# A change to a kernel

A Trainium2 kernel in raw Bass. Each change is traced through the code before it is run; then its result is given, and at the end why.

## The inputs

From the reference program:

~~~python
D_MODEL = 1024
BATCH = 1
SEQ = 256
DEPTH = 1
PLE_DIM = 256
D_FF = 2816
FFN_RES_WEIGHT = 0.5
NORM_EPS = 1e-6
Q_BLOCK = 128
MLA_HEADS = 8
MLA_NOPE = 64
MLA_ROPE = 32
MLA_QK = MLA_NOPE + MLA_ROPE
MLA_V = 64
Q_LORA = 384
KV_LORA = 256
ROPE_BASE = 10000.0
SB_HEADS = 8
SB_HEAD_DIM = 64
SB_WIDTH = SB_HEADS * SB_HEAD_DIM
MLA_WIDTH = MLA_HEADS * MLA_V
COL_CQ = Q_LORA
COL_CKV = KV_LORA
COL_KROPE = MLA_ROPE
COL_SB = 3 * SB_WIDTH
COL_GATES = 2 * D_MODEL
IN_COLS = COL_CQ + COL_CKV + COL_KROPE + COL_SB + COL_GATES
SPLITS = list(np.cumsum([COL_CQ, COL_CKV, COL_KROPE, COL_SB])[:])
CHUNK = 64
EPS = 1e-6
N_HEADS = 16
N_KV_HEADS = 4
HEAD_DIM = 64
ROPE_DIM = HEAD_DIM // 4
ROPE_THETA = 500000.0
IDX_HEADS = 8
IDX_DIM = 64
TOPK_MAX = 256
SSD_D_INNER = 2 * D_MODEL
SSD_HEAD_DIM = 64
SSD_HEADS = SSD_D_INNER // SSD_HEAD_DIM
SSD_GROUPS = 4
SSD_STATE = 128
SSD_CONV = 4
SSD_XBC = SSD_D_INNER + 2 * SSD_GROUPS * SSD_STATE
N_EXPERT_GROUPS = 4
EXPERTS_PER_GROUP = 8
def setup_inputs(seed=0):
    out = dict(first_inputs(seed))
    for name, value in second_inputs(seed + 1).items():
        if name != "x":
            out[name + "_2"] = value
    return out
def setup_inputs(seed=0):
    import zlib
    import numpy as np
    out = dict(_drawn_inputs(seed))
    spreads = {}
    factors = {'ffn1_norm': 2.852,
     'mix_norm': 2.894,
     'q_latent_norm': 5.7,
     'kv_latent_norm': 4.305,
     'q_head_norm': 6.384,
     'k_head_norm': 5.091,
     'ffn2_norm': 3.634,
     'ple_norm': 45.32,
     'q_norm_2': 41.453,
     'k_norm_2': 45.699,
     'idx_k_norm_2': 15.123,
     'conv_b_2': 3.037,
     'ssd_norm_2': 26.608,
     'b_route_group_2': 31.72,
     'b_route_expert_2': 32.536,
     'd_skip_2': 2.889,
     'ffn_norm_2': 8.0}
    for name, (base, spread) in spreads.items():
        noise = np.random.default_rng([zlib.crc32(name.encode()), seed]).standard_normal(out[name].shape)
        drawn = base * np.exp(spread * noise) if base else spread * noise
        out[name] = __import__('jax').numpy.asarray(drawn.astype(out[name].dtype))
    for name, factor in factors.items():
        out[name] = (out[name] * factor).astype(out[name].dtype)
    return out
~~~

## The kernel

This version passes the check below. Parts that the changes do not touch are left out, as marked.

~~~python
from contextlib import ExitStack
import numpy as np
import concourse.bass as bass
from concourse import mybir
ALU = mybir.AluOpType
ACT = mybir.ActivationFunctionType
F32 = mybir.dt.float32
F32R = mybir.dt.float32r
I32 = mybir.dt.int32
AX = mybir.AxisListType.X
P = 128
T = 256
NT = T // P
D = 1024
KD = D // P
FF = 2816
NF = FF // 256
# ... lines 18 to 26 left out
NX = (DI + 2 * SG * SN) // P
TAPS = 4
NE, EG, EPG, EH = 32, 4, 8, 256
# ... lines 30 to 44 left out
NSLOT = 3
SLAB = 2048
CONST_AT = {}
def constants():
    j, i = np.arange(P)[:, None], np.arange(P)[None, :]
    wide = lambda a: np.broadcast_to(np.asarray(a, np.float64), (P, np.size(a)))
    ones, zeros = np.ones((P, P)), np.zeros((P, P))
    s = np.arange(T)[None, :]
    half = HD // 4 // 2
# ... lines 54 to 72 left out
    at = 0
# ... lines 74 to 78 left out
def two_blocks(nc, a, out):
    with ExitStack() as ctx:
        def sb(name, shape, dt=F32, scope=ctx):
            return scope.enter_context(nc.sbuf_tensor("sb_" + name, shape, dt))
        bank = [ctx.enter_context(nc.psum_tensor(f"bank{i}", [P, 512], F32)) for i in range(8)]
        sems = {}
        norms = ("n1", "n2", "n3", "n4", "n5", "n6")
        ffns = (("ffn1", NF), ("ffn2", NF), ("moe", NE))
        heads = ("hq", "hk", "ik", "k2", "q2")
# ... lines 88 to 94 stand in the diff
                  [("head_turn", [(nm + "_turn", 6) for nm in turned])],
                  [("attn_" + k, [(nm + "_" + k, c * n // 2) for nm, n in attn]) for k, c in
                   (("s", 2), ("mx", 4), ("nm", 2), ("exp", 4), ("rs", 2), ("pn", 4), ("pt", 2), ("ptc", 2), ("av", 2),
                    ("ohi", 1), ("olo", 1))],
                  [("merge_" + k, [("mg_" + k, 4), ("m2_" + k, 4)]) for k in ("a", "b", "s", "hi", "lo")],
# ... lines 100 to 118 left out
        def S(name):
            sem = place.get(name, (name, 0))[0]
            if sem not in sems:
                sems[sem] = ctx.enter_context(nc.semaphore(sem))
            return sems[sem]
        def reach(name, count):
            base = place.get(name, (name, 0))[1]
            return S(name), count + base if base else count
        raw = sb("raw", [P, NSLOT, SLAB])
        whi = sb("whi", [P, NSLOT, SLAB], F32R)
        wlo = sb("wlo", [P, NSLOT, SLAB], F32R)
        X = sb("X", [P, NT, D])
        with ExitStack() as pa:
            Uh = sb("Uh", [P, KD, T], F32R, pa)
            Ul = sb("Ul", [P, KD, T], F32R, pa)
        deep_uh = sb("deep_uh", [P, SLAB])
        deep_ul = sb("deep_ul", [P, SLAB])
        xn = sb("xn", [P, NT, D])
# ... lines 137 to 140 left out
        sgh = sb("sgh", [P, 2, 512])
# ... lines 142 to 153 left out
        def const(name, lo=0, hi=None):
            at, n = CONST_AT[name]
            return C[:, at + lo:at + (n if hi is None else hi)]
        ident = const("ident")
        stat_at = {}
        def stat(name, n):
            if name not in stat_at:
                stat_at[name] = sum(v[1] for v in stat_at.values())
                stat_at[name] = (stat_at[name], n)
            at, _ = stat_at[name]
            assert at + n <= 320
            return st[:, at:at + n]
# ... lines 166 to 168 left out
        gain_at, at = {}, 0
# ... lines 170 to 175 left out
        def gcol(name, i):
            return G[:, gain_at[name] + i:gain_at[name] + i + 1]
        pb_list = [("q_head_norm", QK), ("k_head_norm", QK), ("q_norm_2", HD), ("k_norm_2", HD), ("idx_k_norm_2", HD),
                   ("dt_bias_2", SH), ("a_log_2", SH), ("d_skip_2", SH), ("b_route_group_2", EG), ("b_route_expert_2", NE)]
        pb_at, at = {}, 0
# ... lines 181 to 186 left out
        with ExitStack() as p1:
# ... lines 188 to 191 left out
            GT = sb("GT", [P, 16, T], F32, p1)
# ... lines 193 to 199 left out
            OMh = sb("OMh", [P, 4, T], F32R, p1)
            OMl = sb("OMl", [P, 4, T], F32R, p1)
# ... lines 202 to 255 left out
        PP = GT[:, 0:8].rearrange("p (t a) n -> p t (a n)", t=NT)
# ... lines 257 to 260 left out
        slab_of, slabs, loops = {}, [], {}
# ... lines 262 to 274 left out
        for i, (lo, hi) in enumerate([(0, 256), (256, 512), (512, C1_SQ)]):
            slab(f"lat{i}", w[:, :, lo:hi], KD, hi - lo)
        for j, nm in enumerate(("sq", "sk", "sv")):
# ... lines 278 to 297 left out
        for nm, lo, hi in (("k", C2_K, C2_V), ("v", C2_V, C2_IQ), ("iq0", C2_IQ, C2_IQ + 256), ("iq1", C2_IQ + 256, C2_IK)):
# ... lines 299 to 325 left out
        moe = slab_of["moe"] = len(slabs)
        over = moe + 3 * NE
# ... lines 328 to 358 left out
        def part_cols(i):
            kc, ncol = slabs[i][1:] if i not in range_of_loops else (2, SLAB // 2)
            return [slice(lo * ncol, hi * ncol) for lo, hi in parts(kc)]
        pe, act, dve, pool = nc.tensor, nc.scalar, nc.vector, nc.gpsimd
        def load(sp, i, q=None, src=None):
# ... lines 364 to 371 left out
            kc, ncol = (src.shape[1], src.shape[2]) if src is not None else slabs[i][1:]
            src = slabs[i][0] if src is None else src
            for h, (lo, hi) in enumerate(parts(kc)):
# ... lines 375 to 378 left out
                sp.dma_start(dst, src[:, lo:hi]).then_inc(S(f"raw_full{i % NSLOT}{h}"), 16)
        def split_hi(i, q=None):
            off = 0 if q is None else q
            for h, c in enumerate(part_cols(i)):
                if h == 0 and (i >= NSLOT or q is not None):
                    nc.scalar.wait_ge(*reach("slab_used", i - NSLOT + 1 + 3 * off))
                turn = i // NSLOT + 1 if i < over else taken_by_slot[i % NSLOT] + (i - over) // NSLOT + 1
                nc.scalar.wait_ge(*reach(f"raw_full{i % NSLOT}{h}", 16 * turn + 16 * off))
# ... lines 387 to 392 stand in the diff
                nc.vector.wait_ge(*reach("hi_done", 2 * i + h + 1 + 6 * off))
                nc.vector.tensor_tensor(wlo[:, i % NSLOT, c], raw[:, i % NSLOT, c], whi[:, i % NSLOT, c].bitcast(F32),
                                        ALU.subtract).then_inc(S("lo_done"), 1)
        def expert_hi(i, h):
            c = slice(h * H, (h + 1) * H)
            if h == 0:
                act.wait_ge(*reach("slab_used", i - NSLOT + 1))
            act.wait_ge(*arrived(i, h))
            act.activation(whi[:, i % NSLOT, c], buffers[buffer_of[i]][:, c], ACT.Copy).then_inc(S("hi_done"), 1)
        def expert_lo(i, h):
            c = slice(h * H, (h + 1) * H)
            dve.wait_ge(*reach("hi_done", 2 * i + h + 1))
            dve.tensor_tensor(wlo[:, i % NSLOT, c], buffers[buffer_of[i]][:, c], whi[:, i % NSLOT, c].bitcast(F32),
                              ALU.subtract).then_inc(S("lo_done"), 1)
        nxt = {"hi": 0, "lo": 0}
        def hi_upto(name, k=0):
            n = min((slab_of[name] if isinstance(name, str) else name) + k + NSLOT, len(slabs))
            while nxt["hi"] < n:
                i = nxt["hi"]
                if moe <= i < over:
                    expert_hi(i, 0)
                    expert_hi(i, 1)
                else:
                    split_hi(i)
                nxt["hi"] += 1
        def lo_upto(name, k=0):
            n = min((slab_of[name] if isinstance(name, str) else name) + k + NSLOT, len(slabs))
            while nxt["lo"] < n:
                i = nxt["lo"]
                if moe <= i < over:
                    expert_lo(i, 0)
                    expert_lo(i, 1)
                else:
                    split_lo(i)
                nxt["lo"] += 1
        def used(eng, name, k=0):
            eng.wait_ge(*reach("slab_used", slab_of[name] + k + 1))
        owner = [None] * 8
        def claim(b, sem, count):
            if owner[b] is not None:
                pe.wait_ge(*reach(owner[b][0], owner[b][1]))
            owner[b] = (sem, count)
        def mm3(o, lh, ll, rh, rl, start, stop):
            pe.matmul(o, lh, rh, start=start, stop=False, skip_group_check=True)
            pe.matmul(o, lh, rl, start=False, stop=False, skip_group_check=True)
            return pe.matmul(o, ll, rh, start=False, stop=stop, skip_group_check=True)
        def wslab(i, kc, ncol):
            sl = i % NSLOT
            v = lambda w: w[:, sl, 0:kc * ncol].rearrange("p (k n) -> p k n", n=ncol)
            return v(whi), v(wlo)
        fresh = []
# ... lines 444 to 454 left out
        def by_feature(i, b, xh, xl, kc, ncol, k0=0, n0=0, n1=None, start=True, stop=True):
            wh, wl = wslab(i, kc, ncol)
            n1 = ncol // P if n1 is None else n1
# ... lines 458 to 462 left out
        def by_token(i, b, xh, xl, kc, ncol, k0=0, c0=0, c1=None, tiles=range(NT), step=256, start=True):
            wh, wl = wslab(i, kc, ncol)
            c1 = ncol if c1 is None else c1
            for k, n in chunk_order(kc, range(len(tiles)), xh):
                tk = slice(tiles[n] * P, (tiles[n] + 1) * P)
                last = mm3(bank[b][:, n * step:n * step + c1 - c0], xh[:, k0 + k, tk], xl[:, k0 + k, tk], wh[:, k, c0:c1],
                           wl[:, k, c0:c1], start and n == 0 and k == 0, k == kc - 1)
            return last
# ... lines 471 to 485 stand in the diff
            pool.wait_ge(*reach("pool_chain", pool_chain[0]))
            w = ss.shape[1]
            pool.tensor_tensor(r, ss, halves[:, 0:w], ALU.pow).then_inc(S(done), 1)
        pool_chain = [0]
        halves = stat("halves", 32)
        def pool_norm(nm):
# ... lines 492 to 531 stand in the diff
                pe.wait_ge(*reach("lo_done", 2 * (g + 1 + (0 if q is None else 3 * q))))
                pe.wait_ge(*reach(nm + "_h", i + 1))
                wh, wl = wslab(g, 2, 1024)
                for t in range(NT):
                    for half in range(2):
                        for k in range(2):
                            f = slice(k * T + t * P, k * T + (t + 1) * P)
                            c = slice(half * 512, (half + 1) * 512)
                            m = mm3(bank[2 * t + half][:, :], hh_[:, f], hl_[:, f], wh[:, k, c], wl[:, k, c], False, last and k == 1)
# ... lines 541 to 547 stand in the diff
                up(i + 1, b + 2, i)
                down(i, b + 4, i)
            down(n - 1, b + 3 * n - 1, None, True)
        def act_ffn(nm, n):
            b = slab_of[nm]
            def silu(i, used_by):
                act.wait_ge(*reach("slab_used", used_by))
                if not (isinstance(i, int) and i == 0):
                    act.wait_ge(*reach(nm + "_mul", i))
# ... lines 557 to 575 left out
                dve.tensor_tensor(sgh[:, 1], sgh[:, 0], bank[5][:, :], ALU.mult).then_inc(S(nm + "_mul"), 1)
# ... lines 577 to 788 left out
                by_token(i, 4 + j, SUh[:, :, u], SUl[:, :, u], KD, 256, tiles=[0]).then_inc(S("slab_used"), 1)
# ... lines 790 to 931 left out
        def dve_head_scale(nm, buf, H, d, gain, out=None):
# ... lines 933 to 1003 left out
        def act_attention(nm, H, scale, outh):
            nmx, sm = stat("att_1", 32), stat("att_2", 32)
            for i in range(H + 5):
                if i < H:
                    act.wait_ge(*reach(nm + "_nm", i + 1))
                    for t, (lo, hi) in enumerate(((0, P), (P, 3 * P))):
                        act.activation(aw[:, i % 3, lo:hi], aw[:, i % 3, lo:hi], ACT.Exp, bias=nmx[:, 2 * i + t:2 * i + t + 1],
                                       scale=scale, accum_out=sm[:, 2 * i + t:2 * i + t + 1]).then_inc(S(nm + "_exp"), 1)
# ... lines 1012 to 1017 left out
                h = i - 4
# ... lines 1019 to 1024 stand in the diff
            return (2, 3, 5, 6)[j] if j < 4 else 7
# ... lines 1026 to 1029 left out
        def rt(name, n):
            if name not in rt_at:
                rt_at[name] = sum(v[1] for v in rt_at.values()), n
            at, _ = rt_at[name]
# ... lines 1034 to 1075 left out
        def _(sp):
# ... lines 1077 to 1096 left out
            for part in range(4):
# ... lines 1098 to 1100 left out
                sp.dma_start(out[0, t * P:(t + 1) * P, c], X[:, t, c]).then_inc(S("out"), 16)
            sp.wait_ge(*reach("out", 64))
        @block.scalar
        def _(_e):
            act.preload_act_table(ACT.Silu)
            act.dma_start(C[:, 0:P], a["const"][:, 0:P]).then_inc(S("ld_ident"), 16)
            for name, n in gain_rows:
                at = gain_at[name]
# ... lines 1109 to 1122 stand in the diff
                          allow_slow_non_contiguous=True).then_inc(S("ld_pos"), 16)
            for name, n in pb_list:
                at = pb_at[name][0]
                act.dma_start(PB[:, at:at + n], a[name][0].partition_broadcast(P)).then_inc(S("ld_pb"), 16)
            act.wait_ge(*reach("angles", 2))
# ... lines 1128 to 1134 stand in the diff
                n = slabs[slab_of[f"lat{i}"]][2]
                act.activation(CQ[:, :, i * 256:i * 256 + n], bank[i].rearrange("p (t n) -> p t n", t=NT)[:, :, 0:n],
                               ACT.Copy).then_inc(S("lat_ev"), 1)
            act.preload_act_table_set("natural_log_exp_and_others")
            act.wait_ge(*reach("lat_ev", 3))
            for t in range(NT):
                act.activation(xn[:, t, 0:QL], CQ[:, t, 0:QL], ACT.Square, accum_out=stat("lat", 4)[:, t:t + 1]).then_inc(S("lat_ss"), 1)
                act.activation(xn[:, t, QL:QL + KVL], CQ[:, t, QL:QL + KVL], ACT.Square,
                               accum_out=stat("lat", 4)[:, 2 + t:3 + t]).then_inc(S("lat_ss"), 1)
            for j, (nm, dst) in enumerate((("sq", sqT), ("sk", skT))):
                for i in range(2):
                    hi_upto(f"{nm}{i}")
                    used(act, f"{nm}{i}")
                    act.activation(dst[:, 2 * i:2 * i + 2].rearrange("p c n -> p (c n)"), bank[3 + 2 * j + i][:, :], ACT.Copy,
                                   scale=0.125 if nm == "sq" else 1.0).then_inc(S("sqk_ev"), 1)
# ... lines 1150 to 1211 left out
            for q in range(4):
                act.activation(GT[:, 4 * q:4 * q + 4].rearrange("p c n -> p (c n)"), GT[:, 4 * q:4 * q + 4].rearrange("p c n -> p (c n)"),
                               ACT.Sigmoid).then_inc(S("gsig"), 1)
            for q in range(4):
                hi_upto(f"sbr{q // 2}")
                act.wait_ge(*reach("mg_s", q + 1))
# ... lines 1218 to 1240 stand in the diff
            outs += [("k", 4, K2[:].rearrange("p t h d -> p t (h d)"), 256), ("v", 5, V2[:], 256),
                     ("iq0", 6, IQ[:, :, 0:4].rearrange("p t h d -> p t (h d)"), 256),
                     ("iq1", 7, IQ[:, :, 4:8].rearrange("p t h d -> p t (h d)"), 256),
                     ("ik_dt", 0, IKW[:], HD + IH), ("ik_dt", 0, ssm[:, 0:2], SH)]
            for nm, b, dst, n in outs:
                hi_upto(nm)
                used(act, nm)
                act.activation(dst, tok(b, n, HD + IH if n == SH else 0), ACT.Copy).then_inc(S("b2_ev"), 1)
# ... lines 1249 to 1361 left out
            for c in range(8):
# ... lines 1363 to 1369 left out
                if c % 2:
                    act.wait_ge(*reach("yz", c + 1))
                    for t in range(NT):
                        act.wait_ge(*reach("yg_ss", 2 * (c // 2) + t)) if c > 1 or t else act.wait_ge(*reach("seg_m", 16))
                        act.activation(awf[:, 0:512], XS[:, t, c // 2 * 512:c // 2 * 512 + 512], ACT.Square,
                                       accum_out=stat("yg", 8)[:, 4 * t + c // 2:4 * t + c // 2 + 1]).then_inc(S("yg_ss"), 1)
            gate2_out(6)
            gate2_out(7)
            for j in range(8):
                act.wait_ge(*reach("yt_tr", j + 1))
                for c in range(2):
                    act.activation(YTh[:, 2 * j + c], bank[j % 4][:, c * T:(c + 1) * T], ACT.Copy,
                                   scale=gcol("ssd_norm_2", 2 * j + c)).then_inc(S("yt_hi"), 1)
# ... lines 1383 to 1386 left out
            for q in range(4):
                v = G2[:, 4 * q:4 * q + 4].rearrange("p c n -> p (c n)")
                act.activation(v, v, ACT.Sigmoid).then_inc(S("g2sig"), 1)
            for q in range(4):
# ... lines 1391 to 1398 stand in the diff
            act.preload_act_table(ACT.Exp)
            act.wait_ge(*reach("r_gl", 1))
            act.activation(rt("gexp", 8), rt("gexp", 8), ACT.Exp).then_inc(S("r_e"), 1)
            for c in range(KD):
                act.wait_ge(*reach("su_mm", c + 1))
                act.activation(SUh[:, c].rearrange("p g n -> p (g n)"), bank[su_bank[c]][:, :], ACT.Copy,
                               scale=gcol("ffn_norm_2", c)).then_inc(S("su_hi"), 1)
# ... lines 1406 to 1419 left out
            with act.If(flag != 0):
# ... lines 1421 to 1423 left out
                for c in range(KD):
                    act.wait_ge(*reach("su_mm", KD + c // 4 + 1))
                    act.activation(SUh[:, c, 0], bank[4 + c // 4][:, c % 4 * P:(c % 4 + 1) * P], ACT.Copy,
                                   scale=gcol("ffn_norm_2", c)).then_inc(S("su_hi"), 1)
# ... lines 1428 to 1431 left out
        def _(_e):
            dve.memset(zero[:, :].bitcast(F32), 0.0).then_inc(S("zeroed"), 1)
            n_ld = 16 * (len(gain_rows) + 1)
            for j, (rows, nr, sem) in enumerate(((rows1, n_rows1, "gains"), (rows2, n_rows2, "gains"))):
# ... lines 1436 to 1442 stand in the diff
                chain[0] += 1
# ... lines 1444 to 1446 left out
            posf = stat("posf", NT)
# ... lines 1448 to 1455 left out
            c1 = 6.28125
# ... lines 1457 to 1466 left out
            link(dve.tensor_tensor(r2, r2, rope1[:, 2], ALU.add))
# ... lines 1468 to 1474 stand in the diff
                for k, (lo, hi) in enumerate(((0, QL), (QL, QL + KVL))):
                    dve.tensor_scalar(CQ[:, t, lo:hi], CQ[:, t, lo:hi], stat("lat", 4)[:, 2 * k + t:2 * k + t + 1], None,
                                      ALU.mult).then_inc(S("lat_n"), 1)
            lo_upto("sv1")
            for c in range(5):
                dve.wait_ge(*reach("lt_hi", min(5, c // 2 * 2 + 2)))
                gain = gcol("q_latent_norm", c) if c < 3 else gcol("kv_latent_norm", c - 3)
# ... lines 1482 to 1521 left out
            for q in range(4):
# ... lines 1523 to 1529 left out
                dve.tensor_tensor(sgh[:, q % 2], ga, gb, ALU.add).then_inc(S("mg_s"), 1)
                dve.wait_ge(*reach("mg_hi", q + 1))
                u = slice(2 * q, 2 * q + 2)
                dve.tensor_tensor(Ul[:, u].rearrange("p c n -> p (c n)"), sgh[:, q % 2], Uh[:, u].rearrange("p c n -> p (c n)").bitcast(F32),
                                  ALU.subtract).then_inc(S("mg_lo"), 1)
# ... lines 1535 to 1560 stand in the diff
            ik4 = IKW[:, :, 0:HD].unsqueeze(2)
            R2 = HD // 4 // 2
# ... lines 1563 to 1733 left out
            for q in range(4):
# ... lines 1735 to 1741 left out
                dve.tensor_tensor(sgh[:, q % 2], ga, gb, ALU.add).then_inc(S("m2_s"), 1)
                dve.wait_ge(*reach("m2_hi", q + 1))
# ... lines 1744 to 1756 stand in the diff
            def rlink(ins):
# ... lines 1758 to 1760 left out
            tk = lambda at, n: bank[0].rearrange("p (t n) -> p t n", t=NT)[:, :, at:at + n]
# ... lines 1762 to 1785 left out
            dve.tensor_scalar(oh, gr, 0.0, None, ALU.is_equal).then_inc(S("oh"), 1)
# ... lines 1787 to 1792 left out
            rlink(dve.scalar_tensor_tensor(key, rt("oh", 8), -FAR, ahead, ALU.mult, ALU.add))
# ... lines 1794 to 1806 left out
                dve.scalar_tensor_tensor(SUl[:, c].rearrange("p g n -> p (g n)"), bank[su_bank[c]][:, :], gcol("ffn_norm_2", c),
                                         SUh[:, c].rearrange("p g n -> p (g n)").bitcast(F32), ALU.mult,
                                         ALU.subtract).then_inc(S("su_lo"), 1)
# ... lines 1810 to 1818 left out
            rlink(dve.tensor_tensor(mine, rt("oh", 8), ahead, ALU.mult))
# ... lines 1820 to 1827 left out
            dve.tensor_copy(OV[:], ov).then_inc(S("over"), 1)
# ... lines 1829 to 1849 left out
                    dve.scalar_tensor_tensor(SUl[:, c, 0], bank[4 + c // 4][:, c % 4 * P:(c % 4 + 1) * P], gcol("ffn_norm_2", c),
                                             SUh[:, c, 0].bitcast(F32), ALU.mult, ALU.subtract).then_inc(S("su_lo"), 1)
# ... lines 1852 to 1855 left out
        def _(_e):
# ... lines 1857 to 1872 left out
                pool.tensor_tensor(aw[:, 2 + i % 2], aw[:, 2 + i % 2], const("earlier"), ALU.mult).then_inc(S("sb_spm"), 1)
# ... lines 1874 to 1903 left out
            pool.wait_ge(*reach("over", 1))
# ... lines 1905 to 1908 left out
        def _(_e):
            pe.wait_ge(*reach("ld_ident", 16))
            pe.wait_ge(*reach("ld_rows", 16 * (len(gain_rows) + 1)))
# ... lines 1912 to 1923 stand in the diff
            for j, nm in enumerate(("sq", "sk")):
                for i in range(2):
                    s_ = need(f"{nm}{i}")
                    claim(3 + 2 * j + i, "sqk_ev", 2 * j + i + 1)
                    by_feature(s_, 3 + 2 * j + i, Uh, Ul, KD, 256).then_inc(S("slab_used"), 1)
# ... lines 1929 to 2013 left out
            for c in range(2):
# ... lines 2015 to 2041 stand in the diff
            def xbc(j):
                s_ = need(f"xbc{j}")
                claim(xbc_bank(j), "xb_ev", 3 * j + 1)
                by_feature(s_, xbc_bank(j), Uh, Ul, KD, 256).then_inc(S("slab_used"), 1)
# ... lines 2046 to 2191 left out
            for q in range(4):
                claim(4 + q, "m2_b", q + 1)
                for k in range(2):
                    if q == 0 and k == 1:
# ... lines 2196 to 2217 stand in the diff
            oh = [rt("oh", 8)[:, EG * t:EG * (t + 1)] for t in range(NT)]
            ahead = const("earlier", 0, P)
# ... lines 2220 to 2281 left out
~~~

## The check

Each version is built for the chip and then run in the instruction-level simulator with its race detector on. The run must end, and the outputs must be finite and agree with the reference within bounds. A version can fail by a data race, a semaphore race, a deadlock, NaN or inf, wrong values, a read of memory that it has not written, or a refusal by the build. The simulator fills memory that was never written with NaN and refuses most reads of bytes that still belong to an earlier tile.

## Change 1, to the kernel above

~~~diff
--- before.py
+++ after.py
@@ -88,7 +88,8 @@
         turned = ("hq", "hk", "iq", "ik", "k2", "q2")
         attn = (("mla", MH), ("dsa", H2))
         shared = [[("norm_" + k, [(nm + "_" + k, c) for nm in norms]) for k, c in
-                   (("ss", NT), ("tr", KD // 2), ("hi", KD), ("r", NT), ("xn", NT), ("lo", KD))],
+                   (("ss", NT), ("tr", KD // 2), ("hi", NT * KD), ("r", NT), ("xn", NT), ("lo", NT * KD))],
+                  [("tile", [("t_x2", 1), ("pp_mm", 3), ("t_x4", 1), ("t_x5", 1)])],
                   [("ffn_" + k, [(nm + "_" + k, n) for nm, n in ffns]) for k in ("silu", "mul", "h", "hh")],
                   [("ffn_x", [("ffn1_x", 4), ("ffn2_x", 4)]), ("ffn_acc", [("ffn1_acc", 3), ("ffn2_acc", 3)])],
                   [("head_" + k, [(nm + "_" + k, c) for nm in heads]) for k, c in (("sq", NT), ("red", NT), ("r", 1), ("scaled", 2))],
@@ -387,6 +388,14 @@
                 if h == 0 and i not in range_of_loops and isinstance(slabs[i][0], tuple):
                     nc.scalar.wait_ge(*reach(f"raw_full{i % NSLOT}1", 16 * (i // NSLOT + 1)))
                 nc.scalar.activation(whi[:, i % NSLOT, c], raw[:, i % NSLOT, c], ACT.Copy).then_inc(S("hi_done"), 1)
+        def half_lo(i, h):
+            if moe <= i < over:
+                expert_lo(i, h)
+            else:
+                c = part_cols(i)[h]
+                nc.vector.wait_ge(*reach("hi_done", 2 * i + h + 1))
+                nc.vector.tensor_tensor(wlo[:, i % NSLOT, c], raw[:, i % NSLOT, c], whi[:, i % NSLOT, c].bitcast(F32),
+                                        ALU.subtract).then_inc(S("lo_done"), 1)
         def split_lo(i, q=None):
             off = 0 if q is None else q
             for h, c in enumerate(part_cols(i)):
@@ -471,15 +480,88 @@
         def need(name):
             pe.wait_ge(*reach("lo_done", 2 * slab_of[name] + 2))
             return slab_of[name]
-        def act_norm(nm, ready, gain):
-            for t in range(NT):
-                act.wait_ge(*reach(ready[0], ready[1 + t]))
-                act.activation(xn[:, t], X[:, t], ACT.Square, accum_out=stat("norm", 4)[:, t:t + 1]).then_inc(S(nm + "_ss"), 1)
-            for j in range(KD // 2):
-                act.wait_ge(*reach(nm + "_tr", j + 1))
-                for c in range(2):
-                    act.activation(Uh[:, 2 * j + c], bank[4 + j][:, c * T:(c + 1) * T], ACT.Copy,
-                                   scale=gcol(gain, 2 * j + c)).then_inc(S(nm + "_hi"), 1)
+        turn_banks = {"n1": (6, 7, 2, 3), "n2": (6, 7, 4, 5), "n3": (6, 7, 0, 1), "n4": (6, 7, 2, 3), "n5": (6, 7, 4, 5),
+                      "n6": (4, 5, 6, 7)}
+        def turn_out(nm, t, c):
+            return bank[turn_banks[nm][2 * t + c // 4]][:, c % 4 * P:(c % 4 + 1) * P]
+        def tile_cols(t):
+            return slice(t * P, (t + 1) * P)
+        def act_square(nm, t, ready=None):
+            if ready is not None:
+                act.wait_ge(*reach(*ready))
+            act.activation(xn[:, t], X[:, t], ACT.Square, accum_out=stat("norm", 4)[:, t:t + 1]).then_inc(S(nm + "_ss"), 1)
+        def act_turned(nm, t, gain, chunks=range(KD)):
+            for c in chunks:
+                act.wait_ge(*reach(nm + "_tr", 2 * t + c // 4 + 1))
+                act.activation(Uh[:, c, tile_cols(t)], turn_out(nm, t, c), ACT.Copy, scale=gcol(gain, c)).then_inc(S(nm + "_hi"), 1)
+        def dve_scaled(nm, t):
+            dve.wait_ge(*reach(nm + "_r", t + 1))
+            dve.tensor_scalar(xn[:, t], X[:, t], stat("norm", 4)[:, 2 + t:3 + t], None, ALU.mult).then_inc(S(nm + "_xn"), 1)
+        def dve_turned(nm, t, gain, chunks=range(KD)):
+            for c in chunks:
+                dve.wait_ge(*reach(nm + "_hi", KD * t + c + 1))
+                dve.scalar_tensor_tensor(Ul[:, c, tile_cols(t)], turn_out(nm, t, c), gcol(gain, c),
+                                         Uh[:, c, tile_cols(t)].bitcast(F32), ALU.mult, ALU.subtract).then_inc(S(nm + "_lo"), 1)
+        def pe_turn(nm, t):
+            pe.wait_ge(*reach(nm + "_xn", t + 1))
+            for c in range(KD):
+                if c % 4 == 0:
+                    claim(turn_banks[nm][2 * t + c // 4], nm + "_lo", KD * t + c + 4)
+                last = pe.transpose(turn_out(nm, t, c), xn[:, t, c * P:(c + 1) * P], ident)
+                if c % 4 == 3:
+                    last.then_inc(S(nm + "_tr"), 1)
+        def feature_tile(i, b, t, xh, xl, nm=None, at_chunk=None):
+            wh, wl = wslab(i, KD, 256)
+            for k in range(KD):
+                if at_chunk is not None and k == at_chunk[0]:
+                    at_chunk[1]()
+                if k in (0, KD // 2):
+                    pe.wait_ge(*reach("lo_done", 2 * i + (2 if k else 1)))
+                if nm is not None:
+                    pe.wait_ge(*reach(nm + "_lo", KD * t + k + 1))
+                for n in range(2):
+                    f = slice(n * P, (n + 1) * P)
+                    last = mm3(bank[b][:, n * T + t * P:n * T + (t + 1) * P], wh[:, k, f], wl[:, k, f], xh[:, k, tile_cols(t)],
+                               xl[:, k, tile_cols(t)], t + k + n == 0, k == KD - 1)
+            return last
+        def token_tile(i, b, t, xh, xl, kc, ncol, at=0, c0=0, c1=None, start=True, made=None, at_chunk=None):
+            wh, wl = wslab(i, kc, ncol)
+            c1 = ncol if c1 is None else c1
+            for k in range(kc):
+                if at_chunk is not None and k == at_chunk[0]:
+                    at_chunk[1]()
+                if k in (0, (kc + 1) // 2):
+                    pe.wait_ge(*reach("lo_done", 2 * i + (2 if k else 1)))
+                if made is not None:
+                    pe.wait_ge(*reach(made[0], made[1] + k // made[2] + 1))
+                last = mm3(bank[b][:, at:at + c1 - c0], xh[:, k, tile_cols(t)], xl[:, k, tile_cols(t)], wh[:, k, c0:c1],
+                           wl[:, k, c0:c1], start and k == 0, k == kc - 1)
+            return last
+        def tokens_by_pairs(names, banks, done, made, tile_done, in_last):
+            for j in range(2):
+                s0, s1 = slab_of[names[2 * j]], slab_of[names[2 * j + 1]]
+                b = banks[2 * j:2 * j + 2]
+                for t in range(NT):
+                    claim(b[t], done, 2 * j + t + 1)
+                if j == 0:
+                    for t in range(NT):
+                        last = token_tile(s0, b[t], t, Uh, Ul, KD, 256, made=made(t))
+                    last.then_inc(S("slab_used"), 1)
+                    for t in range(NT):
+                        last = token_tile(s1, b[t], t, Uh, Ul, KD, 256, at=256, start=False)
+                    last.then_inc(S("slab_used"), 1)
+                else:
+                    token_tile(s0, b[0], 0, Uh, Ul, KD, 256)
+                    token_tile(s1, b[0], 0, Uh, Ul, KD, 256, at=256, start=False).then_inc(S(tile_done), 1)
+                    token_tile(s0, b[1], 1, Uh, Ul, KD, 256).then_inc(S("slab_used"), 1)
+                    token_tile(s1, b[1], 1, Uh, Ul, KD, 256, at=256, start=False, at_chunk=in_last).then_inc(S("slab_used"), 1)
+        def pair_done(eng, names, tile_done, n):
+            if n < 2:
+                used(eng, names[1])
+            elif n == 2:
+                eng.wait_ge(*reach(tile_done, 1))
+            else:
+                used(eng, names[3])
         def pool_rsqrt(r, ss, n, done):
             pool.tensor_scalar(ss, ss, 1.0 / n, EPS, ALU.mult, ALU.add).then_inc(S("pool_chain"), 1)
             pool_chain[0] += 1
@@ -492,40 +574,23 @@
             for t in range(NT):
                 pool.wait_ge(*reach(nm + "_ss", t + 1))
                 pool_rsqrt(stat("norm", 4)[:, 2 + t:3 + t], stat("norm", 4)[:, t:t + 1], D, nm + "_r")
-        def dve_norm(nm, gain):
-            for t in range(NT):
-                dve.wait_ge(*reach(nm + "_r", t + 1))
-                dve.tensor_scalar(xn[:, t], X[:, t], stat("norm", 4)[:, 2 + t:3 + t], None, ALU.mult).then_inc(S(nm + "_xn"), 1)
-            for j in range(KD // 2):
-                dve.wait_ge(*reach(nm + "_hi", 2 * j + 2))
-                for c in range(2):
-                    dve.scalar_tensor_tensor(Ul[:, 2 * j + c], bank[4 + j][:, c * T:(c + 1) * T], gcol(gain, 2 * j + c),
-                                             Uh[:, 2 * j + c].bitcast(F32), ALU.mult, ALU.subtract).then_inc(S(nm + "_lo"), 1)
-        def pe_norm(nm):
-            for t in range(NT):
-                pe.wait_ge(*reach(nm + "_xn", t + 1))
-                for j in range(KD // 2):
-                    if t == 0:
-                        claim(4 + j, nm + "_lo", 2 * j + 2)
-                    for c in range(2):
-                        last = pe.transpose(bank[4 + j][:, c * T + t * P:c * T + (t + 1) * P],
-                                            xn[:, t, (2 * j + c) * P:(2 * j + c + 1) * P], ident)
-                    if t == NT - 1:
-                        last.then_inc(S(nm + "_tr"), 1)
-            fresh.append((nm + "_lo", 1, Uh))
-        def pe_ffn(nm, n):
+        def pe_ffn(nm, n, norm):
             b = slab_of[nm]
+            claim(4, nm + "_silu", n)
+            claim(5, nm + "_mul", n)
+            feature_tile(b, 4, 0, Uh, Ul, norm)
+            feature_tile(b + 1, 5, 0, Uh, Ul, None, (5, lambda: pe_turn(norm, 1)))
+            feature_tile(b, 4, 1, Uh, Ul, norm).then_inc(S("slab_used"), 1)
+            feature_tile(b + 1, 5, 1, Uh, Ul).then_inc(S("slab_used"), 1)
+            pe.wait_ge(*reach("zeroed", 1))
             for k in range(4):
                 claim(k, nm + "_x", k + 1)
                 pe.matmul(bank[k][:, :], zero[:, 0:P], zero[:, :], start=True, stop=False, skip_group_check=True)
-            claim(4, nm + "_silu", n)
-            claim(5, nm + "_mul", n)
             def up(i, g, q=None):
                 off = 0 if q is None else 3 * q
                 for j, done in enumerate(("_silu", "_mul")):
                     pe.wait_ge(*reach("lo_done", 2 * (g + j + 1 + off)))
-                    if i is not None:
-                        pe.wait_ge(*reach(nm + done, i))
+                    pe.wait_ge(*reach(nm + done, i))
                     by_feature(g + j, 4 + j, Uh, Ul, KD, 256).then_inc(S("slab_used"), 1)
             def down(i, g, q=None, last=False):
                 hh_, hl_ = (hh, hl) if not last else (hh_last, hl_last)
@@ -541,7 +606,6 @@
                         if last and 2 * t + half < 3:
                             m.then_inc(S(nm + "_acc"), 1)
                 m.then_inc(S("slab_used"), 1)
-            up(None, b)
             up(1, b + 2)
             down(0, b + 4)
             with pe.Fori(1, n - 1) as i:
@@ -1019,6 +1083,7 @@
                 if h >= 0 and h % 2 == 1:
                     act.wait_ge(*reach(nm + "_av", h + 1))
                     act.activation(outh[:, h // 2], bank[5 + (h // 2) % 2][:, 0:T], ACT.Copy).then_inc(S(nm + "_ohi"), 1)
+        pp_bank, pg_bank = (4, 5, 0, 1), (4, 5, 0, 1)
         gate2_bank = (7, 4, 7, 0, None, None, 6, 7)
         su_bank = (4, 5, 6, 7, 1, 3, 6, 7)
         def xbc_bank(j):
@@ -1109,14 +1174,14 @@
                 act.dma_start(rows1[at:at + n, :], a[name].rearrange("o (c p) -> (o c) p", p=P)).then_inc(S("ld_rows"), 16)
             act.dma_start(rows2[0:n_rows2, :], a["conv_w_2"].rearrange("o t (c p) -> (o t c) p", p=P)).then_inc(S("ld_rows"), 16)
             for t in range(NT):
-                act.wait_ge(*reach(f"ld_x{t}", 16))
-                act.activation(xn[:, t], X[:, t], ACT.Square, accum_out=stat("norm", 4)[:, t:t + 1]).then_inc(S("n1_ss"), 1)
+                act_square("n1", t, (f"ld_x{t}", 16))
             act.wait_ge(*reach("gains", 2))
-            for j in range(KD // 2):
-                act.wait_ge(*reach("n1_tr", j + 1))
-                for c in range(2):
-                    act.activation(Uh[:, 2 * j + c], bank[4 + j][:, c * T:(c + 1) * T], ACT.Copy,
-                                   scale=gcol("ffn1_norm", 2 * j + c)).then_inc(S("n1_hi"), 1)
+            for t in range(NT):
+                act_turned("n1", t, "ffn1_norm")
+                if t == 0:
+                    split_hi(0)
+                    split_hi(1)
+                    nxt["hi"] = 2
             hi_upto("ffn1")
             act.dma_start(C[:, P:], a["const"][:, P:]).then_inc(S("ld_const"), 16)
             act.dma_start(pos[:], a["positions"].rearrange("o (t p) -> p (o t)", p=P),
@@ -1128,7 +1193,10 @@
             act.activation(SIN1, rope1[:, 4], ACT.Sin).then_inc(S("rope1"), 1)
             act.activation(COS1, rope1[:, 5], ACT.Sin).then_inc(S("rope1"), 1)
             act_ffn("ffn1", NF)
-            act_norm("n2", ("ffn1_x", 2, 4), "mix_norm")
+            for t in range(NT):
+                act_square("n2", t, ("ffn1_x", 2 * t + 2))
+            for t in range(NT):
+                act_turned("n2", t, "mix_norm")
             for i in range(3):
                 hi_upto(f"lat{i}")
                 used(act, f"lat{i}")
@@ -1218,23 +1286,43 @@
                 act.activation(Uh[:, 2 * q:2 * q + 2].rearrange("p c n -> p (c n)"), sgh[:, q % 2], ACT.Copy).then_inc(S("mg_hi"), 1)
             act.wait_ge(*reach("p_tr", 1))
             act.activation(OMh[:, 0:2].rearrange("p c n -> p (c n)"), bank[6][:, :], ACT.Copy).then_inc(S("p_hi"), 1)
+            hi_upto("wout2")
+            act_square("n3", 0, ("x2", 3))
             hi_upto("wout3")
-            act_norm("n3", ("x2", 4, 4), "ffn2_norm")
+            act_turned("n3", 0, "ffn2_norm")
+            act_square("n3", 1, ("x2", 4))
+            act_turned("n3", 1, "ffn2_norm")
             act.preload_act_table(ACT.Silu)
             act_ffn("ffn2", NF)
             act.preload_act_table(ACT.Sigmoid)
-            act_norm("n4", ("ffn2_x", 2, 4), "ple_norm")
-            hi_upto("pproj")
-            used(act, "pproj")
-            for c in range(4):
-                act.activation(PP[:, :, c * 256:(c + 1) * 256], bank[c].rearrange("p (t n) -> p t n", t=NT), ACT.Copy).then_inc(S("pp_ev"), 1)
-            for c in range(4):
-                hi_upto(f"pgate{c}")
-                used(act, f"pgate{c}")
-                if c >= 2:
-                    act.wait_ge(*reach("x4", c - 1))
-                act.activation(sgh[:, c % 2], bank[4 + c][:, :], ACT.Sigmoid).then_inc(S("pg"), 1)
-            act_norm("n5", ("x4", 4, 4), "attn_norm_2")
+            for t in range(NT):
+                act_square("n4", t, ("ffn2_x", 2 * t + 2))
+            for t in range(NT):
+                for half in range(2):
+                    if t + half < 2:
+                        act.wait_ge(*reach("pp_mm", 2 * t + half + 1))
+                    else:
+                        used(act, "pproj")
+                    act.activation(PP[:, t, half * 512:(half + 1) * 512], bank[pp_bank[2 * t + half]][:, :], ACT.Copy).then_inc(S("pp_ev"), 1)
+                act_turned("n4", t, "ple_norm")
+            pgates = [f"pgate{c}" for c in range(4)]
+            def ple_gate(n):
+                pair_done(act, pgates, "t_x4", n)
+                if n >= 2:
+                    act.wait_ge(*reach("x4", n - 1))
+                act.activation(sgh[:, n % 2], bank[pg_bank[n]][:, :], ACT.Sigmoid).then_inc(S("pg"), 1)
+            hi_upto("pgate1")
+            ple_gate(0)
+            ple_gate(1)
+            hi_upto("pgate2")
+            ple_gate(2)
+            act_square("n5", 0, ("x4", 3))
+            hi_upto("pgate3")
+            act_turned("n5", 0, "attn_norm_2", range(0, 4))
+            ple_gate(3)
+            act_turned("n5", 0, "attn_norm_2", range(4, KD))
+            act_square("n5", 1, ("x4", 4))
+            act_turned("n5", 1, "attn_norm_2")
             act.preload_act_table_set("natural_log_exp_and_others")
             tok = lambda b, n, at=0: bank[b].rearrange("p (t n) -> p t n", t=NT)[:, :, at:at + n]
             outs = [(f"q{i}", i, xn[:, :, i * 256:(i + 1) * 256], 256) for i in range(4)]
@@ -1391,8 +1479,12 @@
                 hi_upto(f"ws{q}1")
                 act.wait_ge(*reach("m2_s", q + 1))
                 act.activation(Uh[:, 2 * q:2 * q + 2].rearrange("p c n -> p (c n)"), sgh[:, q % 2], ACT.Copy).then_inc(S("m2_hi"), 1)
+            hi_upto("wo2")
+            act_square("n6", 0, ("x5", 3))
             hi_upto("wo3")
-            act_norm("n6", ("x5", 4, 4), "ffn_norm_2")
+            act_turned("n6", 0, "ffn_norm_2")
+            act_square("n6", 1, ("x5", 4))
+            act_turned("n6", 1, "ffn_norm_2")
             for t in range(NT):
                 act.activation(XNh[:, t], xn[:, t], ACT.Copy).then_inc(S("xn_hi"), 1)
             hi_upto("router")
@@ -1436,7 +1528,13 @@
                 dve.wait_ge(*reach("rows_tr", j + 1))
                 dve.tensor_copy(G[:, j * P:j * P + nr], bank[j][:, 0:nr]).then_inc(S("gains"), 1)
             dve.wait_ge(*reach("gains", 2))
-            dve_norm("n1", "ffn1_norm")
+            dve_scaled("n1", 0)
+            dve_scaled("n1", 1)
+            dve_turned("n1", 0, "ffn1_norm")
+            split_lo(0)
+            split_lo(1)
+            nxt["lo"] = 2
+            dve_turned("n1", 1, "ffn1_norm")
             lo_upto("ffn1")
             chain = [0]
             def link(ins):
@@ -1468,7 +1566,11 @@
             for v in (r, r2):
                 dve.tensor_scalar(v, v, lim, -lim, ALU.min, ALU.max).then_inc(S("angles"), 1)
             dve_ffn("ffn1", NF)
-            dve_norm("n2", "mix_norm")
+            dve_scaled("n2", 0)
+            dve_turned("n2", 0, "mix_norm", range(0, 4))
+            dve_scaled("n2", 1)
+            dve_turned("n2", 0, "mix_norm", range(4, KD))
+            dve_turned("n2", 1, "mix_norm")
             lo_upto("lat2")
             dve.wait_ge(*reach("lat_r", 2))
             for t in range(NT):
@@ -1535,26 +1637,51 @@
             dve.wait_ge(*reach("p_hi", 1))
             dve.tensor_tensor(OMl[:, 0:2].rearrange("p c n -> p (c n)"), bank[6][:, :],
                               OMh[:, 0:2].rearrange("p c n -> p (c n)").bitcast(F32), ALU.subtract).then_inc(S("p_lo"), 1)
-            for i in range(4):
-                lo_upto(f"wout{i}")
-                used(dve, f"wout{i}")
-                xs_ = X[:, :, i * 256:(i + 1) * 256]
-                dve.tensor_tensor(xs_, xs_, bank[i].rearrange("p (t n) -> p t n", t=NT), ALU.add).then_inc(S("x2"), 1)
-            dve.wait_ge(*reach("x2", 4))
-            dve_norm("n3", "ffn2_norm")
+            def x_part(n):
+                return X[:, n % 2, n // 2 * 512:(n // 2 + 1) * 512]
+            def add_pair(names, tile_done, n, done):
+                pair_done(dve, names, tile_done, n)
+                dve.tensor_tensor(x_part(n), x_part(n), bank[n][:, :], ALU.add).then_inc(S(done), 1)
+            def add_and_turn(names, tile_done, done, nm, gain):
+                lo_upto(names[1])
+                add_pair(names, tile_done, 0, done)
+                add_pair(names, tile_done, 1, done)
+                lo_upto(names[2])
+                add_pair(names, tile_done, 2, done)
+                dve_scaled(nm, 0)
+                nxt["lo"] += 1
+                last = nxt["lo"] - 1
+                half_lo(last, 0)
+                dve_turned(nm, 0, gain, range(0, 4))
+                add_pair(names, tile_done, 3, done)
+                dve_turned(nm, 0, gain, range(4, KD))
+                half_lo(last, 1)
+                dve_scaled(nm, 1)
+                dve_turned(nm, 1, gain)
+            add_and_turn([f"wout{i}" for i in range(4)], "t_x2", "x2", "n3", "ffn2_norm")
             dve_ffn("ffn2", NF)
-            dve_norm("n4", "ple_norm")
-            for c in range(4):
-                lo_upto(f"pgate{c}")
-                dve.wait_ge(*reach("pg", c + 1))
-                dve.wait_ge(*reach("pp_ev", c + 1))
-                g3 = sgh[:, c % 2].rearrange("p (t n) -> p t n", t=NT)
-                dve.tensor_tensor(g3, g3, PP[:, :, c * 256:(c + 1) * 256], ALU.mult).then_inc(S("pm"), 1)
-                dve.wait_ge(*reach("pm", c + 1))
-                xs_ = X[:, :, c * 256:(c + 1) * 256]
-                dve.tensor_tensor(xs_, xs_, g3, ALU.add).then_inc(S("x4"), 1)
-            dve.wait_ge(*reach("x4", 4))
-            dve_norm("n5", "attn_norm_2")
+            dve_scaled("n4", 0)
+            dve_scaled("n4", 1)
+            for t in range(NT):
+                dve_turned("n4", t, "ple_norm")
+            def ple_add(n):
+                dve.wait_ge(*reach("pg", n + 1))
+                dve.wait_ge(*reach("pp_ev", 2 * (n % 2) + n // 2 + 1))
+                dve.tensor_tensor(sgh[:, n % 2], sgh[:, n % 2], PP[:, n % 2, n // 2 * 512:(n // 2 + 1) * 512], ALU.mult).then_inc(S("pm"), 1)
+                dve.wait_ge(*reach("pm", n + 1))
+                dve.tensor_tensor(x_part(n), x_part(n), sgh[:, n % 2], ALU.add).then_inc(S("x4"), 1)
+            lo_upto("pgate1")
+            ple_add(0)
+            ple_add(1)
+            lo_upto("pgate2")
+            ple_add(2)
+            dve_scaled("n5", 0)
+            dve_turned("n5", 0, "attn_norm_2", range(0, 4))
+            ple_add(3)
+            dve_turned("n5", 0, "attn_norm_2", range(4, KD))
+            lo_upto("pgate3")
+            dve_scaled("n5", 1)
+            dve_turned("n5", 1, "attn_norm_2")
             lo_upto("ik_dt")
             dve.wait_ge(*reach("b2_ev", 10))
             cos2, sin2 = (const(n).rearrange("p (t d) -> p t d", t=NT) for n in ("cos2", "sin2"))
@@ -1744,13 +1871,7 @@
                 u = slice(2 * q, 2 * q + 2)
                 dve.tensor_tensor(Ul[:, u].rearrange("p c n -> p (c n)"), sgh[:, q % 2], Uh[:, u].rearrange("p c n -> p (c n)").bitcast(F32),
                                   ALU.subtract).then_inc(S("m2_lo"), 1)
-            for i in range(4):
-                lo_upto(f"wo{i}")
-                used(dve, f"wo{i}")
-                xs_ = X[:, :, i * 256:(i + 1) * 256]
-                dve.tensor_tensor(xs_, xs_, bank[i].rearrange("p (t n) -> p t n", t=NT), ALU.add).then_inc(S("x5"), 1)
-            dve.wait_ge(*reach("x5", 4))
-            dve_norm("n6", "ffn_norm_2")
+            add_and_turn([f"wo{i}" for i in range(4)], "t_x5", "x5", "n6", "ffn_norm_2")
             lo_upto("router")
             used(dve, "router")
             n_r = [0]
@@ -1912,12 +2033,15 @@
             for j, (rows, nr) in enumerate(((rows1, n_rows1), (rows2, n_rows2))):
                 claim(j, "gains", j + 1)
                 pe.transpose(bank[j][:, 0:nr], rows[0:nr, :], ident[0:nr, 0:nr]).then_inc(S("rows_tr"), 1)
-            pe_norm("n1")
-            pe.wait_ge(*reach("zeroed", 1))
-            pe_ffn("ffn1", NF)
+            pe_turn("n1", 0)
+            pe_ffn("ffn1", NF, "n1")
             pe.wait_ge(*reach("ld_const", 16))
-            pe_norm("n2")
-            for i in range(3):
+            pe_turn("n2", 0)
+            claim(0, "lat_ev", 1)
+            s_ = slab_of["lat0"]
+            token_tile(s_, 0, 0, Uh, Ul, KD, 256, made=("n2_lo", 0, 1), at_chunk=(6, lambda: pe_turn("n2", 1)))
+            token_tile(s_, 0, 1, Uh, Ul, KD, 256, at=256, start=False, made=("n2_lo", KD, 1)).then_inc(S("slab_used"), 1)
+            for i in range(1, 3):
                 s_ = need(f"lat{i}")
                 claim(i, "lat_ev", i + 1)
                 by_token(s_, i, Uh, Ul, KD, slabs[s_][2]).then_inc(S("slab_used"), 1)
@@ -2015,27 +2139,33 @@
                 for t in range(NT):
                     last = pe.transpose(bank[6][:, c * T + t * P:c * T + (t + 1) * P], aw[:, t, c * P:(c + 1) * P], ident)
             last.then_inc(S("p_tr"), 1)
-            fresh.append(("mg_lo", 2, Uh))
-            for i in range(4):
-                s_ = need(f"wout{i}")
-                claim(i, "x2", i + 1)
-                by_token(s_, i, Uh, Ul, KD, 256).then_inc(S("slab_used"), 1)
-            pe_norm("n3")
-            pe_ffn("ffn2", NF)
-            pe_norm("n4")
+            tokens_by_pairs([f"wout{i}" for i in range(4)], (0, 1, 2, 3), "x2", lambda t: ("mg_lo", 0, 2), "t_x2",
+                            (4, lambda: pe_turn("n3", 0)))
+            pe_ffn("ffn2", NF, "n3")
             pe.wait_ge(*reach("p_lo", 1))
-            s_ = need("pproj")
-            for c in range(4):
-                claim(c, "pp_ev", c + 1)
-                last = by_token(s_, c, OMh, OMl, 2, 1024, c0=c * 256, c1=(c + 1) * 256)
-            last.then_inc(S("slab_used"), 1)
-            for c in range(4):
-                s_ = need(f"pgate{c}")
-                claim(4 + c, "pg", c + 1)
-                by_token(s_, 4 + c, Uh, Ul, KD, 256).then_inc(S("slab_used"), 1)
-            pe_norm("n5")
+            s_ = slab_of["pproj"]
+            for t in range(NT):
+                for half in range(2):
+                    b = pp_bank[2 * t + half]
+                    claim(b, "pp_ev", 2 * t + half + 1)
+                    last = token_tile(s_, b, t, OMh, OMl, 2, 1024, c0=half * 512, c1=(half + 1) * 512)
+                    last.then_inc(S("pp_mm" if t + half < 2 else "slab_used"), 1)
+                pe_turn("n4", t)
+            tokens_by_pairs([f"pgate{c}" for c in range(4)], pg_bank, "pg", lambda t: ("n4_lo", KD * t, 1), "t_x4",
+                            (6, lambda: pe_turn("n5", 0)))
+            for t in range(NT):
+                for i in range(3):
+                    if t == 0:
+                        claim(i, "b2_ev", i + 1)
+                    last = token_tile(slab_of[f"q{i}"], i, t, Uh, Ul, KD, 256, at=256 * t, start=t == 0,
+                                      made=("n5_lo", KD * t, 1) if i == 0 else None,
+                                      at_chunk=(2, lambda: pe_turn("n5", 1)) if (t, i) == (0, 2) else None)
+                    if t:
+                        last.then_inc(S("slab_used"), 1)
             for n, (nm, b) in enumerate((("q0", 0), ("q1", 1), ("q2", 2), ("q3", 3), ("k", 4), ("v", 5), ("iq0", 6), ("iq1", 7),
                                          ("ik_dt", 0))):
+                if n < 3:
+                    continue
                 s_ = need(nm)
                 claim(b, "b2_ev", n + 1 if n < 8 else 10)
                 by_token(s_, b, Uh, Ul, KD, slabs[s_][2]).then_inc(S("slab_used"), 1)
@@ -2196,22 +2326,21 @@
                         pe.wait_ge(*reach("yt_lo", 16))
                     s_ = need(f"ws{q}{k}")
                     by_feature(s_, 4 + q, YTh, YTl, KD, 256, k0=KD * k, start=k == 0, stop=k == 1).then_inc(S("slab_used"), 1)
-            fresh.append(("m2_lo", 2, Uh))
-            for i in range(4):
-                s_ = need(f"wo{i}")
-                claim(i, "x5", i + 1)
-                by_token(s_, i, Uh, Ul, KD, 256).then_inc(S("slab_used"), 1)
+            tokens_by_pairs([f"wo{i}" for i in range(4)], (0, 1, 2, 3), "x5", lambda t: ("m2_lo", 0, 2), "t_x5",
+                            (4, lambda: pe_turn("n6", 0)))
             def idle_turns(n, b):
                 for _ in range(n):
                     pe.matmul(bank[b][:, :], zero[:, 0:P], zero[:, :], start=True, stop=True, skip_group_check=True)
-            pe.wait_ge(*reach("x5", 2))
-            idle_turns(10, 1)
-            pe_norm("n6")
+            need("router")
+            claim(0, "oh", 1)
+            s_ = slab_of["router"]
+            wide = dict(kc=KD, ncol=EG + NE)
+            token_tile(s_, 0, 0, Uh, Ul, made=("n6_lo", 0, 1), **wide)
+            pe.wait_ge(*reach("x5", 4))
+            idle_turns(8, 1)
+            pe_turn("n6", 1)
             idle_turns(3, 1)
-            s_ = need("router")
-            claim(0, "oh", 1)
-            by_token(s_, 0, Uh, Ul, KD, EG + NE).then_inc(S("slab_used"), 1)
-            pe.wait_ge(*reach("x5", 4))
+            token_tile(s_, 0, 1, Uh, Ul, at=256, start=False, made=("n6_lo", KD, 1), **wide).then_inc(S("slab_used"), 1)
             idle_turns(7, 1)
             pe.wait_ge(*reach("oh", 1))
             claim(2, "over", 1)
~~~

### Trace

1. Hunks in order.
- `shared`: `norm_hi` and `norm_lo` grow to NT*KD = 16 counts per norm; a new semaphore `tile` carries `t_x2` (1), `pp_mm` (3), `t_x4` (1), `t_x5` (1).
- `half_lo`: one half of `split_lo`, touching `wlo`, `hi_done`, `lo_done`.
- `act_norm` becomes `act_square`/`act_turned`; new `dve_scaled`, `dve_turned`, `pe_turn`, `feature_tile`, `token_tile`, `tokens_by_pairs`, `pair_done`, `turn_banks`.
- `dve_norm`, `pe_norm` removed; `pe_ffn` does its first up pair per token tile in banks 4, 5, then zeroes banks 0-3.
- `pp_bank`, `pg_bank` = (4, 5, 0, 1).
- ScalarE, VectorE and TensorE programs for n1 to n6 interleaved per tile; `X` updated through `x_part`.

2. Semaphore counts. `pe_turn` increments `_tr` twice per tile, 4 = KD//2. `_hi`, `_lo`: 8 per tile, 16. `pp_mm` has 3 places; `then_inc(S("pp_mm" if t + half < 2 ...` fires for (0,0), (0,1), (1,0), so 3, and ScalarE waits for 1, 2, 3. `tile` runs 1, 2-4, 5, 6 in TensorE order. `slab_used` stays one per slab, in slab order: pairs s0, s1; q0, q1, q2 at t=1. Counts agree.

3. Same-bank access during a turn. `turn_out` puts four chunks in one bank. `act_turned` chunk c waits `_tr` ≥ 2t + c//4 + 1 and reads `bank[...][:, c%4*P:...]`. `dve_turned` chunk c waits only `dve.wait_ge(*reach(nm + "_hi", KD * t + c + 1))` and reads the same columns. For n1, t=0: chunks 0-3 are in bank 6. VectorE reads bank 6 columns 0:128 once `n1_hi` ≥ 1, while ScalarE's chunks 1, 2, 3 read bank 6 columns 128:512 on all 128 partitions.

4. Does anything order those reads? ScalarE's chunk 1 waits only `n1_tr` ≥ 1, already met; no wait on `n1_lo`. VectorE's earlier waits are `rows_tr` 1 and 2, `gains` 2, `n1_r` 1 and 2, none of which follows ScalarE's chunk 3. The removed `dve_norm` waited `_hi` ≥ 2j+2, that is for both ScalarE reads of bank 4+j, before its own read; that whole-bank wait went with the block. The Trainium skill, PSUM — Partial Sum Buffer, states that two engines on one bank and quadrant at once collide, ScalarE read against VectorE read included, even on disjoint columns. VectorE chunk 0 and ScalarE chunks 1-3 are unordered on bank 6 on every schedule: a PSUM bank conflict. It repeats in bank 7 (chunks 4-7), banks 2, 3 (t=1) and in every later norm.

5. Earlier accesses of n1. `pe_turn("n1", 0)` waits `n1_xn` 1, claims banks 6, 7, unowned so far. `dve_scaled` writes `xn[:, t]` after `n1_r`, which follows `n1_ss`. Nothing faults before step 4's pair.

6. First FFN, deadlock question. `feature_tile(b, 4, 0, ...)` needs `lo_done` 1, 2 and `n1_lo` 1-8; VectorE gives `n1_lo` 8, then `split_lo(0)`, `split_lo(1)`, fed by ScalarE's `split_hi(0)`, `split_hi(1)`, which need only loads. `pe_turn("n1", 1)` at chunk 5 needs `n1_xn` 2, given early. Zeroing claims banks 2, 3 with owner `n1_lo` 12, 16, so it waits for those reads. No cycle, provided `ffn1` is slab 0; the slab list's head is left out.

7. Accumulation in `feature_tile`. `start` is `t + k + n == 0`, one clear of bank 4; n=1 and t=1 use columns 256:384, 128:256, 384:512, found clear and overwritten. Transposes between them go to other banks (2, 3 for n1; 0, 1 for n3). Sound.

8. n3 with `wout`. VectorE `dve_scaled("n3", 0)` reads `X[:, 0]`, written by adds 0 and 2; it waits `n3_r` 1, after `n3_ss`, after `x2` ≥ 3. `act_turned("n3", 0)` overwrites `Uh[:, c, 0:128]` while TensorE reads tile 1 columns only; tile 0 reads ended before `t_x2`. Tile 1's overwrite follows `n3_xn` 2, `x2` 4, `used(wout3)`. Closed.

9. Cycle question at `half_lo`. After `lo_upto(wout2)` the next slab is wout3+2 = `ffn2`+1. Its `hi_done` comes from `hi_upto("wout3")`, which waits `slab_used` ≥ index(wout2)+1, incremented before `pe_turn("n3", 0)`. ScalarE's earlier `act_square("n3", 0)` needs `x2` 3, from `t_x2`. Both `lo_done` increments stay in order. TensorE needs `half_lo(last, 1)` at k=4 of `feature_tile(b + 1, ...)`, before `pe_turn("n3", 1)` at k=5; VectorE issues it ahead of `dve_scaled(nm, 1)`. It runs through.

10. n3 banks. `pe_turn("n3", 1)` claims banks 0, 1 with owners `x2` 1, 2, the adds that read them. `pe_ffn` claims 4, 5 from their merge owners; banks 6, 7 likewise through `claim`. Bank 6's `p_tr` claim is in omitted lines.

11. `pproj` and n4. The removed `hi_upto("pproj")` asks who splits slab `pproj`; the tails of `act_ffn` and `dve_ffn` are left out, so this stays open. t=0 claims 4, 5 (owners `ffn2_silu`, `ffn2_mul`); t=1 claims 0, 1 (`ffn2_x` 1, 2). `pe_turn("n4", 0)` uses 6, 7 and `pe_turn("n4", 1)` uses 2, 3 (`ffn2_x` 3, 4). ScalarE order pp_ev 1, 2, turn 0, pp_ev 3, 4, turn 1 matches TensorE. The `pgate0`, `pgate1` splits come at the latest from the printed `hi_upto("pgate1")` and `lo_upto("pgate1")`, which follow the n4 turns.

12. `ple_add`. n=0..3 waits `pp_ev` 1, 3, 2, 4 for `PP` parts (t,half) = (0,0), (1,0), (0,1), (1,1): matching. `pg_bank` 4, 5 hold j=0 tiles 0, 1; banks 0, 1 hold j=1. `ple_gate(2)` waits `x4` 1 before rewriting `sgh[:, 0]`. VectorE's `lo_upto("pgate3")` comes late, but it covers pgate3+2 = q1, which TensorE needs only after `n5_lo` 8. `pe_turn("n5", 1)` claims 4, 5 from `pg` 1, 2; later `claim(4, "b2_ev")` waits `n5_lo` 12. Closed.

13. Router. `claim(0, "oh", 1)` waits `x5` 1; `idle_turns(8, 1)` follows `x5` 4; `pe_turn("n6", 1)` reuses 6, 7 and `pe_turn("n6", 0)` 4, 5, through `claim`. `XNh` copies of `xn` follow `n6_tr` 4. No further fault is visible.

14. Weighing. Counts, accumulation flags and the printed wait chains close. The open item of step 11 lies late and in omitted lines. The unordered ScalarE and VectorE reads of one PSUM bank in `act_turned` and `dve_turned` hold on every schedule and are met in the very first norm, at bank 6. The forecast is a data race of the PSUM bank conflict kind; a pass would need the detector to accept two engines reading disjoint columns of a bank.

Verdict before the run: it fails with a data race (chance of passing: 17 in 100).

### Result

The version failed with a data race.

~~~text
PsumBankConflict: PSUM bank conflict (core 0): DVE READ(bank6) and the earlier Activation READ(bank6) both use PSUM bank 6, partitions 0-31, and nothing orders them: the earlier instruction is Activation instruction #18 and engine DVE is only synchronized with Activation instructions through #15.
Prior Instruction I-1095 : ACT Activation wait:S[norm_tr]>=1 out=[dt.float32r@sb_Uh_set+768:[[2048, 128], [1, 128]]] in=[dt.float32@bank6_set+384:[[512, 128], [1, 128]], 0, dt.float32@sb_G_set+3:[[256, 128], [1, 1]], 0] func=ActivationFunctionType.Copy  update:S[norm_hi]++1
Current Instruction I-3469 : DVE TensorScalarPtr wait:S[norm_hi]>=1 out=[dt.float32r@sb_Ul_set:[[2048, 128], [1, 128]]] in=[dt.float32@bank6_set:[[512, 128], [1, 128]], dt.float32@sb_G_set:[[256, 128], [1, 1]], dt.float32@sb_Uh_set:[[2048, 128], [1, 128]]] op0=AluOpType.mult reverse0=False op1=AluOpType.subtract reverse1=False apply_transpose=False is_tensor_scalar_addr=False is_scalar_tensor_tensor=True is_tensor_tensor_scan=False negate_second_output=False  update:S[norm_lo]++1
~~~

## Trying a fix

Steps 3 and 4 found it: DVE's `dve_turned` chunk 0, released at `norm_hi` 1, reads `bank6` while Activation's chunk 3, offset +384, is unordered; DVE has synchronized through #15 only, not #18. `dve_turned` needs `_hi` counted to the end of each four-chunk bank.

~~~diff
--- before.py
+++ after.py
@@ -500,5 +500,5 @@
         def dve_turned(nm, t, gain, chunks=range(KD)):
             for c in chunks:
-                dve.wait_ge(*reach(nm + "_hi", KD * t + c + 1))
+                dve.wait_ge(*reach(nm + "_hi", KD * t + c // 4 * 4 + 4))
                 dve.scalar_tensor_tensor(Ul[:, c, tile_cols(t)], turn_out(nm, t, c), gcol(gain, c),
                                          Uh[:, c, tile_cols(t)].bitcast(F32), ALU.mult, ALU.subtract).then_inc(S(nm + "_lo"), 1)
~~~

Chunks 0-3 now wait for `_hi` 4 and chunks 4-7 for 8, plus 8 in the second tile, so ScalarE has left the bank before VectorE reads it, in all six norms. The split ranges end at chunk 4, so ScalarE supplies each count without needing the waiting VectorE chunks. Sixteen counts remain. What weighs against a pass is the left-out tails that split `lat0`, `pproj` and `pgate0`, and any second conflict hidden by this early stop. Chance of passing: 83 in 100.

The patched version deadlocked.

~~~text
DeadlockException: Deadlock detected!
simulate(): machine quiescent with 44 timeline(s) still parked — deadlock:
  core 0 I-1838: parked on SemWait { wait: SyncWait { sync_type: semaphore, id: 120, ant_name: Some("norm_tr"), wait_mode: sem_ge_imm, wait_value: Some(19), wait_reg: None }, receive_overhead_ns: 8 }
  core 0 I-1840: parked on DeviceAcquire { device: Engine { engine: Activation, component: WAIT_STAGE }, role: OTHER, parts: DeviceParts { mask: 65535, mode: 0 } }
  core 0 I-1842: parked on DeviceAcquire { device: Engine { engine: Activation, component: WAIT_STAGE }, role: OTHER, parts: DeviceParts { mask: 65535, mode: 0 } }
  core 0 I-1844: parked on DeviceAcquire { device: Engine { engine: Activation, component: WAIT_STAGE }, role: OTHER, parts: DeviceParts { mask: 65535, mode: 0 } }
[cut]
~~~

### A second try, on top of the first

The bank conflict is gone; the first try's patch was right, and a deadlock it hid now shows. `norm_tr` counts 4 per norm, so 19 is `n5_tr` 3: ScalarE waits in `act_turned("n5", 1, ...)` for `pe_turn("n5", 1)`. TensorE issues that at chunk 2 of `q2`, whose chunk 0 first waits for its `lo_done`. With `NSLOT` 3, `hi_upto("pgate3")` and `lo_upto("pgate3")` end at `q1`; step 12 placed `q2` wrongly. `hi_upto("q0")`, which splits `q2`, follows the parked wait. The line `(t, i) == (0, 2)` closes the cycle. The message is cut after four entries. The turn has to come before anything that needs `q2`; inside `q1`, already split, it stays among matmuls, whereas an earlier split would take edits on both engines.

~~~diff
--- before.py
+++ after.py
@@ -2160,5 +2160,5 @@
                     last = token_tile(slab_of[f"q{i}"], i, t, Uh, Ul, KD, 256, at=256 * t, start=t == 0,
                                       made=("n5_lo", KD * t, 1) if i == 0 else None,
-                                      at_chunk=(2, lambda: pe_turn("n5", 1)) if (t, i) == (0, 2) else None)
+                                      at_chunk=(2, lambda: pe_turn("n5", 1)) if (t, i) == (0, 1) else None)
                     if t:
                         last.then_inc(S("slab_used"), 1)
~~~

At `q1` the turn needs only `n5_xn` 2 and `pg` 1, 2, all given without `q2`. ScalarE and VectorE then finish the second tile and split `q2`, whose slot `pgate3` has freed, while TensorE waits at `q2`. No count changes, and the turn still reads `xn` before the `q0` copy overwrites it. The n6 and `router` stretch has not run yet, and left-out lines there could hold another fault. Chance of passing: 83 in 100.

The patched version passed the check.

The run confirms both patches together; the patched version was not run on a chip, and the second hunk was not tested without the first. The printed part of the deadlock message shows only ScalarE's entries. TensorE's place in `q2` is read from the code, with `q0`, `q1` and `q2` taken to follow `pgate3` in the slab list, whose lines are left out. "Step 12 placed `q2` wrongly" is not right: step 12 does not name `q2`. They cure both faults. VectorE gives up following ScalarE chunk by chunk within a bank, though it may still read one bank while ScalarE reads the other. The turn moves from `q2` to `q1`. "The turn has to come before anything that needs `q2`" is too strong: an earlier split of `q2` would also serve. The first forecast guessed at left-out tails.

## Why change 1 failed

By the Trainium skill, PSUM — Partial Sum Buffer, two engines must not use one bank and quadrant at once, read against read and disjoint columns included; on a chip, overlapping reads give status 1004 and mostly wrong data. The removed `dve_norm` protected these lines: it waited `_hi` ≥ 2j+2, for both ScalarE reads of a bank.

The second fault falls under another rule: work that the other engines need before they can supply a slab must not stand behind the wait for that slab. Each engine takes its waits in program order, so such a cycle parks all three on every schedule. Before the change `pe_norm("n5")` ran both turns ahead of every `q` slab, so no n5 turn stood behind a `q` slab's `lo_done`.

The trace in hindsight. Steps 3 and 4 decided the first fault, and its conflict is the one reported. The run also settles step 14's doubt: disjoint columns are not accepted. Step 12's "Closed" and step 14's claim that the printed wait chains close are false. Step 12 counted pgate3+2 = `q1` rightly but did not go on to `q2`, which is pgate3+3 and is split only after the second n5 turn. The trace named no second fault, and the first stop hid this one until the second run. Step 6 assumed that `ffn1` is slab 0, and steps 10 and 11 rested on left-out lines (the `p_tr` claim, the tails of `act_ffn` and `dve_ffn`). The patches leave those paths alone and the patched version ran to its end with right values, so these open items held no fault that the check meets.

To carry over. When a change refines per-bank waits into per-chunk waits on a PSUM result that both ScalarE and VectorE read, check that no two chunks in the same bank and quadrant can be read by the two engines at once; disjoint columns do not separate them. When it moves work in among a slab's chunks, check that no split awaited ahead of that work itself waits for it.
